# A change to a kernel

A Trainium2 kernel in Tile. Each change is traced through the code before it is run; then its result is given, and at the end why.

## The inputs

From the reference program:

~~~python
D_MODEL = 1024
BATCH = 1
SEQ = 512
DEPTH = 2
GRID_W = 64
CTX_LEN = 256
HEAD_DIM = 64
NA_HEADS = 8
NA_WIN_ROWS = 8
NA_WIN_COLS = 16
GQA_Q_HEADS = 8
GQA_KV_HEADS = 2
Q_BLOCK = 128
ROPE_THETA = 10000.0
ROPE_AXIS_DIM = HEAD_DIM // 2
NA_DIM = NA_HEADS * HEAD_DIM
GQA_Q_DIM = GQA_Q_HEADS * HEAD_DIM
GQA_KV_DIM = GQA_KV_HEADS * HEAD_DIM
ATT_SPLITS = (NA_DIM, 2 * NA_DIM, 3 * NA_DIM, 3 * NA_DIM + GQA_Q_DIM, 3 * NA_DIM + GQA_Q_DIM + GQA_KV_DIM)
ATT_IN = 3 * NA_DIM + GQA_Q_DIM + 2 * GQA_KV_DIM
RWKV_HEADS = 8
RWKV_HEAD = 64
RWKV_DIM = RWKV_HEADS * RWKV_HEAD
DECAY_LORA = 32
ICLR_LORA = 32
GATE_LORA = 96
RWKV_GN_EPS = 64e-5
RWKV_IN = 4 * RWKV_DIM
MLSTM_HEADS = 4
MLSTM_HEAD = 128
MLSTM_DIM = MLSTM_HEADS * MLSTM_HEAD
MLSTM_CHUNK = 64
MLSTM_IN = 4 * MLSTM_DIM + 4 * MLSTM_HEADS
REC_IN = RWKV_IN + MLSTM_IN
D_MIX = NA_DIM + GQA_Q_DIM
N_EXPERTS = 64
TOP_K = 6
EXPERT_FF = 256
SHARED_FF = 256
ROUTED_SCALE = 2.5
MOE_BLOCK = 128
N_REC_LAYERS = DEPTH // 2
~~~

The reference program's inputs, by name, type and shape:

~~~text
x: float32 [1, 512, 1024]
c: float32 [1, 1024]
ctx: float32 [1, 256, 1024]
c_ctx: float32 [1024]
ada_w: float32 [2, 1024, 6144]
ada_b: float32 [2, 6144]
ln_g: float32 [2, 2, 1024]
ln_b: float32 [2, 2, 1024]
mix_w_out: float32 [2, 1024, 1024]
att_w_in: float32 [1, 1024, 2304]
na_rpb: float32 [1, 8, 15, 31]
qk_gain: float32 [1, 2, 64]
rec_w_in: float32 [1, 1024, 4112]
rwkv_mu: float32 [1, 6, 512]
rwkv_w0: float32 [1, 2, 512]
rwkv_w1: float32 [1, 2, 512, 32]
rwkv_w2: float32 [1, 2, 32, 512]
rwkv_a0: float32 [1, 2, 512]
rwkv_a1: float32 [1, 2, 512, 32]
rwkv_a2: float32 [1, 2, 32, 512]
rwkv_g1: float32 [1, 512, 96]
rwkv_g2: float32 [1, 96, 512]
rwkv_kvec: float32 [1, 2, 512]
rwkv_rk: float32 [1, 8, 64]
rwkv_gn: float32 [1, 2, 512]
mlstm_gate_b: float32 [1, 4, 4]
mlstm_norm: float32 [1, 512]
moe_router: float32 [2, 1024, 64]
moe_bias: float32 [2, 64]
moe_w1: float32 [2, 64, 1024, 256]
moe_w3: float32 [2, 64, 1024, 256]
moe_w2: float32 [2, 64, 256, 1024]
shared_w1: float32 [2, 1024, 256]
shared_w3: float32 [2, 1024, 256]
shared_w2: float32 [2, 256, 1024]
~~~

## The kernel

This version passes the check below. Parts that the changes do not touch are left out, as marked.

~~~python
import math
from contextlib import ExitStack
import numpy as np
import concourse.bass as bass
import concourse.tile as tile
from concourse import mybir
F32 = mybir.dt.float32
F32R = mybir.dt.float32r
BF16 = mybir.dt.bfloat16
I32 = mybir.dt.int32
AF = mybir.ActivationFunctionType
OP = mybir.AluOpType
AX = mybir.AxisListType
PSUM = bass.MemoryType.PSUM
DRAM = bass.MemoryType.DRAM
D = 1024
KT = 8
NLAT = 512
NCTX = 256
NTOK = NLAT + NCTX
# ... lines 21 to 27 left out
def kmajor(w):
    k, n = w.shape
    return np.ascontiguousarray(w.reshape(k // 128, 128, n).transpose(1, 0, 2))
def constants():
    p = np.arange(128)
    c = {}
    ident = np.eye(128, dtype=np.float32)
    upper = (p[:, None] < p[None, :]).astype(np.float32)
    ones = np.ones((128, 128), np.float32)
    slot = np.broadcast_to(1 + p[None, :], (128, 128)).astype(np.float32)
    sel2 = (p[:, None] % 32 == np.arange(2)[None, :])
    c["ident"] = ident
    c["upper"] = upper
    c["ones"] = ones
    c["slot"] = slot
    c["sel2"] = sel2.astype(np.float32)
    c["s768"] = (768.0 + p)[:, None].astype(np.float32)
    aux = np.zeros((128, 6, 3), np.float32)
    aux[:, :, 0] = p[:, None]
    aux[:, :, 1] = 128.0 * np.arange(6)[None, :]
    aux[:, :, 2] = 1.0
    c["aux"] = aux.reshape(128, 18)
    t = token_order()
    inv = 10000.0 ** (-np.arange(0, 32, 2, dtype=np.float32) / np.float32(32))
    inv = inv.astype(np.float32)
    ang = np.concatenate([(t // 64).astype(np.float32)[:, None] * inv,
                          (t % 64).astype(np.float32)[:, None] * inv], -1)
    cos, sin = np.cos(ang), np.sin(ang)
    c2 = np.repeat(cos, 2, -1)
    s2 = np.stack([-sin, sin], -1).reshape(NLAT, 64)
    c["c2"] = c2.reshape(4, 128, 64).transpose(1, 0, 2).reshape(128, 256)
    c["s2"] = s2.reshape(4, 128, 64).transpose(1, 0, 2).reshape(128, 256)
    off, parts, at = {}, [], 0
    for k, v in c.items():
        off[k] = (at, v.shape[1])
        at += v.shape[1]
        parts.append(v.astype(np.float32))
    return np.ascontiguousarray(np.concatenate(parts, 1)), off
def na_bias(rpb):
    t = token_order()
    row, col = t // 64, t % 64
    qb, kb = (0, 16, 48), (0, 8, 32)
    out = np.empty((8, 128, 3, 256), np.float32)
    for v in range(3):
        q = np.arange(128) + qb[v] * 8
        k = np.arange(256) + kb[v] * 8
        dr = row[k][None, :] - row[q][:, None] + 7
        dc = np.clip(col[k][None, :] - col[q][:, None], -15, 15) + 15
        start = np.clip(col[q] - 8, 0, 48)
        inside = (col[k][None, :] >= start[:, None]) & (col[k][None, :] < start[:, None] + 16)
        out[:, :, v, :] = np.where(inside[None], rpb[:, dr, dc], np.float32(NEG))
    return out
def constants_rec():
# ... lines 81 to 84 left out
    c["tri"] = np.stack([s < t, s <= t, s > t, s >= t], 1).reshape(128, 256)
    c["off"] = (s // 16) != (t // 16)[None, :]
    u = np.arange(128)[None, :]
    c["neg"] = np.stack([np.where(p[:, None] <= u, 0.0, NEG), np.where(p[:, None] >= u, 0.0, NEG)], 1).reshape(128, 256)
    c["bsel"] = (p // 64)[:, None] == np.arange(2)[None, :]
    off, parts, at = {}, [], 0
    for k, v in c.items():
        off[k] = (at, v.shape[1])
        at += v.shape[1]
        parts.append(v.astype(np.float32))
    return np.ascontiguousarray(np.concatenate(parts, 1)), off
EVEN_ODD = [0, 2, 4, 6, 1, 3, 5, 7]
def rec_layouts(g, a):
    a["consts_rec"] = constants_rec()[0]
    w = g["rec_w_in"][0]
    gates = np.zeros((D, 128), np.float32)
    for n in range(4):
        at = (0, 64, 32, 96)[n]
        gates[:, at:at + 4] = w[:, 4096 + 4 * n:4100 + 4 * n]
    w = np.concatenate([w[:, :4096], gates], 1)
    a["rec_w"] = np.ascontiguousarray(w.reshape(KT, 128, 33, 128).transpose(2, 1, 0, 3))
    gb = np.zeros((128, 1), np.float32)
    for n in range(4):
        gb[(0, 64, 32, 96)[n]:][:4, 0] = g["mlstm_gate_b"][0, n]
    col = lambda v: v.reshape(v.shape[:-1] + (4, 128))
    cols = [col(g["rwkv_mu"][0]), col(g["rwkv_w0"][0]), col(g["rwkv_a0"][0]), col(g["rwkv_kvec"][0]),
            g["rwkv_rk"][0].reshape(1, 4, 128)]
    cols = np.concatenate(cols, 0).transpose(2, 0, 1).reshape(128, 52)
    a["rec_cols"] = np.concatenate([cols, gb], 1)
    low = np.concatenate([g["rwkv_w1"][0, 0], g["rwkv_w1"][0, 1], g["rwkv_a1"][0, 0], g["rwkv_a1"][0, 1],
                          g["rwkv_g1"][0]], 1)
    a["rec_low"] = np.ascontiguousarray(low.reshape(4, 128, 224).transpose(1, 0, 2))
    a["rec_up"] = np.concatenate([g["rwkv_w2"][0, 0], g["rwkv_w2"][0, 1], g["rwkv_a2"][0, 0], g["rwkv_a2"][0, 1]], 0)
    heads = lambda v: v.reshape(v.shape[:-1] + (8, 64))[..., EVEN_ODD, :].reshape(v.shape)
    a["rec_g2"] = heads(g["rwkv_g2"][0])
    gn = heads(g["rwkv_gn"][0])
    a["rec_gn"] = np.repeat(np.stack([gn[:, 256:], gn[:, :256]], 0), 64, 0)
    a["rec_norm"] = g["mlstm_norm"][0][None]
def layouts(inp):
    g = {k: np.asarray(v) for k, v in inp.items()}
    a = {}
    a["consts"] = constants()[0]
    a["c_cols"] = np.ascontiguousarray(
        np.stack([g["c"][0], g["c_ctx"]], -1).reshape(KT, 128, 2).transpose(1, 0, 2))
    a["ada_w"] = np.ascontiguousarray(
        g["ada_w"].reshape(2, KT, 128, 24, 256).transpose(0, 3, 2, 1, 4))
    a["ada_b"] = np.ascontiguousarray(g["ada_b"].reshape(2, 48, 128).transpose(2, 0, 1))
    x = np.concatenate([g["x"][0][token_order()], g["ctx"][0]], 0)
    a["x_tok"] = x
    a["x_cols"] = kmajor(x.T)
    w = g["att_w_in"][0]
    blocks = [np.concatenate([w[:, p * 128:(p + 1) * 128], w[:, 512 + p * 128:512 + (p + 1) * 128]], 1)
              for p in range(4)]
    va, qb = w[:, 1024:1536], w[:, 1536:2048]
    blocks += [va[:, :256], va[:, 256:], qb[:, :256], qb[:, 256:], w[:, 2048:2304]]
    a["att_w"] = np.stack([kmajor(b) for b in blocks])
    a["na_bias"] = na_bias(g["na_rpb"][0])
    gain = g["qk_gain"][0]
    a["gain"] = np.stack([gain, gain.reshape(2, 32, 2)[:, :, ::-1].reshape(2, 64)], 1)
    rec_layouts(g, a)
    wo = g["mix_w_out"].copy()
    wo[1, :512] = wo[1, :512].reshape(8, 64, D)[EVEN_ODD].reshape(512, D)
    a["w_out"] = np.ascontiguousarray(
        wo.reshape(2, KT, 128, 4, 256).transpose(0, 3, 2, 1, 4))
    a["ln"] = np.stack([g["ln_g"], g["ln_b"]], 2)
    a["ln_cols"] = np.ascontiguousarray(a["ln"].reshape(2, 2, 2, KT, 128).transpose(4, 0, 1, 2, 3))
    a["router"] = np.ascontiguousarray(g["moe_router"].reshape(2, KT, 128, NE).transpose(0, 2, 1, 3))
    a["moe_bias"] = g["moe_bias"]
    def swiglu_block(w1, w3, w2):
        n = w1.shape[0]
        out = np.empty((n, 128, 6144), np.float32)
        up = out[:, :, :4096].reshape(n, 128, KT, 512)
        up[..., :256] = w1.reshape(n, KT, 128, 256).transpose(0, 2, 1, 3)
        up[..., 256:] = w3.reshape(n, KT, 128, 256).transpose(0, 2, 1, 3)
        out[:, :, 4096:].reshape(n, 128, 2, D)[...] = w2.reshape(n, 2, 128, D).transpose(0, 2, 1, 3)
        return out
    for i in range(2):
# ... lines 162 to 167 stand in the diff
        nc = self.nc
        self.cst = es.enter_context(tc.tile_pool(name="cst", bufs=1))
        self.ps = es.enter_context(tc.tile_pool(name="ps", bufs=1, space=PSUM))
        self.dr = es.enter_context(tc.tile_pool(name="dr", bufs=1, space=DRAM))
        self.flip = 0
        carr, off = constants()
        ct = self.cst.tile([128, carr.shape[1]], F32, name="consts")
        nc.sync.dma_start(ct, ins["consts"])
        for k, (at, n) in off.items():
            setattr(self, "k_" + k, ct[:, at:at + n])
        self.k_aux = self.k_aux.rearrange("p (t m) -> p t m", t=6)
        self.k_c2 = self.k_c2.rearrange("p (t m) -> p t m", t=4)
        self.k_s2 = self.k_s2.rearrange("p (t m) -> p t m", t=4)
    def bank(self, shape=(128, 512), dtype=F32):
        return self.ps.tile(list(shape), dtype, name="pb", tag="pb", bufs=4)
    def pair(self, shape=(128, 1024), dtype=F32):
        return self.ps.tile(list(shape), dtype, name="pp", tag="pp", bufs=2)
    def copy(self, out, in_):
        self.flip ^= 1
        if self.flip:
            self.nc.scalar.copy(out, in_)
        else:
            self.nc.vector.tensor_copy(out, in_)
# ... lines 191 to 210 left out
    def ada(self, layer, n, pool, bufs):
# ... lines 212 to 225 left out
        nc.vector.tensor_tensor(out, pc, self.ada_b[:, layer, 2 * n:2 * n + 2, None].to_broadcast([128, 2, 2]),
# ... lines 227 to 231 left out
    def row(self, pool, cols, name, bufs=None):
        nc = self.nc
        out = pool.tile([128, D], F32, name=name, tag=name, bufs=bufs or 1)
        for h in range(2):
            p = self.bank()
            for q in range(4):
                nc.tensor.matmul(p[:, q * 128:(q + 1) * 128], cols[:, 4 * h + q:4 * h + q + 1].to_broadcast([128, 128]),
# ... lines 239 to 241 left out
    def attention(self, mT):
# ... lines 243 to 248 left out
        with tc.tile_pool(name="ada", bufs=1) as adp:
# ... lines 250 to 252 left out
            for j in range(KT):
                xT = adp.tile([128, NTOK], F32, name="xT", tag="xT", bufs=4)
                nc.sync.dma_start(xT, i["x_cols"][:, j])
                for s, sl in ((0, slice(0, NLAT)), (1, slice(NLAT, NTOK))):
# ... lines 257 to 262 left out
        def more_ada(k):
            for _ in range(min(k, len(later))):
# ... lines 265 to 272 left out
        def project_tok(wb, t, p):
            for k in range(KT):
                s = slice(t * 128, (t + 1) * 128)
                self.mm3(p, h_hi[:, k, s], h_lo[:, k, s], wb[0][:, k, :], wb[1][:, k, :], k == 0, k == KT - 1)
        def project_T(wb, c, p):
            cs = slice(c * 128, (c + 1) * 128)
            for sl in (slice(0, NLAT), slice(NLAT, NTOK)):
# ... lines 280 to 282 left out
        HI, LO = slice(0, 64), slice(64, 128)
# ... lines 284 to 312 left out
        def pv(po, pTs, v, cols, sums, pr):
# ... lines 314 to 320 left out
            for s in range(2):
                nc.tensor.matmul(pr[s * 64:s * 64 + 64], rs[:, s:s + 1].to_broadcast([128, 64]), self.k_ident,
                                 start=True, stop=True, tile_position=(0, 64 * s))
        def close_block(po, pr, out):
            r = ap.tile([128, 512], F32, name="r", tag="r", bufs=2)[:, :po.shape[-1]]
            nc.scalar.copy(r, pr)
            nc.vector.tensor_tensor(out, po, r, op=OP.mult)
        def ctx_queries(Q, K, v, cols, out):
            po, pR = self.bank((128, 256)), self.bank((128, 256))
            for b in range(2):
                qs = slice(NLAT + b * 128, NLAT + (b + 1) * 128)
                pTs, sums = [], small(2, "sum")
                for s in range(2):
                    S = self.bank((128, 256))
                    scores(S, Q[s], qs, K[s], slice(NLAT, NTOK))
                    nm = small(1, "nm")
                    nc.vector.reduce_max(nm, S, axis=AX.X)
                    nc.vector.tensor_scalar(nm, nm, -0.125, None, op0=OP.mult)
                    P = ap.tile([128, NTOK], F32, name="P", tag="P", bufs=3)
                    nc.scalar.activation(P[:, :256], S, AF.Exp, bias=nm, scale=0.125, accum_out=sums[:, s:s + 1])
                    pTs.append(transposed(P, 2))
                pv(po[:, b * 128:(b + 1) * 128], pTs, v, cols, sums, pR[:, b * 128:(b + 1) * 128])
            close_block(po, pR, out)
        bp = tc.alloc_tile_pool(name="gqa", bufs=1)
        gain = bp.tile([128, 2, 2, 64], F32, name="gain")
        nc.sync.dma_start(gain, i["gain"].rearrange("a b c -> (a b c)").partition_broadcast(128))
        rot = bp.tile([128, 2, 2, 4, 64], F32, name="rot")
        for a in range(2):
            nc.vector.tensor_tensor(rot[:, a, 0], self.k_c2, gain[:, a, 0][:, None, :].to_broadcast([128, 4, 64]),
                                    op=OP.mult)
            nc.vector.tensor_tensor(rot[:, a, 1], self.k_s2, gain[:, a, 1][:, None, :].to_broadcast([128, 4, 64]),
                                    op=OP.mult)
        qk = bp.tile([128, 6, 10, 64], F32, name="qk")
        vb = bp.tile([128, 6, 128], F32, name="vb")
        ss = bp.tile([128, 6, 10], F32, name="ss")
        for b in range(3):
            wb = weights((8, 6, 7)[b])
            for t in range(6):
                p = self.bank((128, 256))
                project_tok(wb, t, p)
                h0, n = ((8, 2), (0, 4), (4, 4))[b]
                sq = bp.tile([128, 4, 64], F32, name="sq", tag="sq", bufs=2)[:, :n]
                pq = p[:, :n * 64].rearrange("p (h d) -> p h d", d=64)
                nc.scalar.activation(sq, pq, AF.Square)
                nc.vector.tensor_copy(qk[:, t, h0:h0 + n], pq)
                nc.vector.tensor_reduce(ss[:, t, h0:h0 + n], sq, axis=AX.X, op=OP.add)
# ... lines 367 to 371 left out
        for t in range(6):
            n = qk[:, t]
            nc.vector.tensor_tensor(n, n, ss[:, t][:, :, None].to_broadcast([128, 10, 64]), op=OP.mult)
            for a, hs in ((0, slice(0, 8)), (1, slice(8, 10))):
                m = n[:, hs]
                w = [128, hs.stop - hs.start, 64]
                if t < 4:
                    t2 = bp.tile([128, 8, 32, 2], F32, name="t2", tag="t2", bufs=2)[:, :w[1]]
                    m2 = m.rearrange("p h (d e) -> p h d e", e=2)
                    rt = rot[:, a, 1, t].rearrange("p (d e) -> p d e", e=2)
                    for e in range(2):
                        nc.gpsimd.tensor_tensor(t2[:, :, :, e], m2[:, :, :, 1 - e],
                                                rt[:, None, :, e].to_broadcast([128, w[1], 32]), op=OP.mult)
                    nc.vector.tensor_tensor(m, m, rot[:, a, 0, t][:, None, :].to_broadcast(w), op=OP.mult)
                    nc.vector.tensor_tensor(m, m, t2.rearrange("p h d e -> p h (d e)"), op=OP.add)
                else:
                    nc.vector.tensor_tensor(m, m, gain[:, a, 0][:, None, :].to_broadcast(w), op=OP.mult)
# ... lines 389 to 395 left out
        KB = [stack_k(pk, s, bp, 2) for s in range(2)]
        for g in range(4):
# ... lines 398 to 402 left out
            for b in range(4):
                pTs, sums = [], small(2, "sum")
                qs = slice(b * 128, (b + 1) * 128)
                for s in range(2):
                    S = self.pair((128, NTOK))
                    scores(S[:, 0:512], Q[s], qs, KB[kv], slice(0, NLAT))
                    scores(S[:, 512:768], Q[s], qs, KB[kv], slice(NLAT, NTOK))
# ... lines 410 to 412 left out
                    P = ap.tile([128, NTOK], F32, name="P", tag="P", bufs=3)
                    nc.scalar.activation(P, S, AF.Exp, bias=nm, scale=0.125, accum_out=sums[:, s:s + 1])
                    pTs.append(transposed(P, 6))
# ... lines 416 to 419 left out
        bp.release()
# ... lines 421 to 438 left out
        for g in range(4):
# ... lines 440 to 446 left out
            for s in range(2):
                t = np_.tile([128, 3, 256], F32, name="nab", tag="nab", bufs=2)
                nc.sync.dma_start(t, i["na_bias"][2 * g + s])
                bias.append(t)
            cols = [(2 * g + s) * 64 for s in range(2)]
            po, pR = self.bank(), self.bank()
            for b in range(4):
                pTs, sums = [], small(2, "sum")
                qs = slice(b * 128, (b + 1) * 128)
                for s in range(2):
                    S = self.bank()
                    scores(S[:, 0:256], Q[s], qs, K[s], slice(key0[b], key0[b] + 256))
                    scores(S[:, 256:512], Q[s], qs, K[s], slice(NLAT, NTOK))
# ... lines 460 to 467 left out
                    P = ap.tile([128, NTOK], F32, name="P", tag="P", bufs=3)
                    ac = small(2, "ac")
                    nc.scalar.activation(P[:, 0:256], sl, AF.Exp, bias=nm, scale=1.0, accum_out=ac[:, 0:1])
                    nc.scalar.activation(P[:, 256:512], S[:, 256:512], AF.Exp, bias=nm, scale=0.125,
                                         accum_out=ac[:, 1:2])
                    nc.vector.tensor_tensor(sums[:, s:s + 1], ac[:, 0:1], ac[:, 1:2], op=OP.add)
                    pTs.append(transposed(P, 4))
# ... lines 475 to 491 left out
    def layer_tail(self, layer, mT, x_in, finish):
# ... lines 493 to 496 left out
        with ExitStack() as es:
# ... lines 498 to 501 left out
            def columns(pool, h, tag, bufs, parts=True):
# ... lines 503 to 505 left out
                if not parts:
# ... lines 507 to 513 left out
            rk = mo.tile([128, nt, NE], F32, name="rk")
            mask = mo.tile([128, nt, NE], BF16, name="mask")
            aux = mo.tile([128, nt, NE, 6], BF16, name="aux")
            nc.vector.tensor_copy(aux[:, :, :, 0:3], self.k_aux[:, :nt, None, :].to_broadcast([128, nt, NE, 3]))
# ... lines 518 to 525 left out
            slot = mo.tile([128, 128], BF16, name="slot")
            nc.vector.tensor_copy(slot, self.k_slot)
            def route(pool, t, h):
                nc.sync.dma_start(self.rows[layer][t * 128:(t + 1) * 128], h)
                hT = columns(pool, h, "hT", 2, parts=False)
# ... lines 531 to 562 left out
            with ExitStack() as es2:
                rp = es2.enter_context(tc.tile_pool(name="rows", bufs=1))
                g1 = [self.row(rp, self.mod_cols(layer, 2, s), f"g1_{s}") for s in streams]
                G2, B2 = [], []
                for s in streams:
# ... lines 568 to 572 left out
                    G2.append(self.row(rp, c[:, 0], f"G2_{s}"))
                    B2.append(self.row(rp, c[:, 1], f"B2_{s}"))
# ... lines 575 to 585 left out
                def block(t, b, w):
                    p = self.bank((128, 256))
                    s = slice(t * 128, (t + 1) * 128)
                    for k in range(KT):
                        self.mm3(p, m_hi[:, k, s], m_lo[:, k, s], w[0][:, k], w[1][:, k], k == 0, k == KT - 1)
                    c = slice(b * 256, (b + 1) * 256)
# ... lines 592 to 636 left out
            def fetch(idx):
                xg = wp.tile([128, D], F32, name="xg", tag="xg", bufs=3)
                nc.gpsimd.indirect_dma_start(out=xg, out_offset=None, in_=self.rows[layer],
# ... lines 640 to 663 left out
            def shared(t):
                h = wp.tile([128, D], F32, name="xg", tag="xg", bufs=3)
                nc.sync.dma_start(h, self.rows[layer][t * 128:(t + 1) * 128])
                hT = columns(wp, h, "sT", 1, parts=False)
# ... lines 668 to 718 left out
            for n, k in enumerate((0, 2)):
                nc.tensor.matmul(po[:, n], oc[:, k:k + 1].to_broadcast([128, 128]), self.k_ident, start=True, stop=True)
# ... lines 721 to 763 left out
        py = self.pair()
# ... lines 765 to 783 left out
    def scratch(self):
        nc = self.nc
        self.rows, self.acc = [], []
# ... lines 787 to 789 left out
        for n in range(2):
            self.rows.append(self.dr.tile([NTOK + 128, D], F32, name=f"rows{n}"))
            self.acc.append(self.dr.tile([NTOK + 128, D], F32, name=f"acc{n}"))
            nc.sync.dma_start(self.rows[n][NTOK:NTOK + 128], z)
            if n:
                nc.sync.dma_start(self.rows[n][NLAT:NTOK].rearrange("(a p) d -> p a d", p=128),
                                  z[:, None, :].to_broadcast([128, 2, D]))
            nc.sync.dma_start(self.acc[n].rearrange("(a p) d -> p a d", p=128),
                              z[:, None, :].to_broadcast([128, 7, D]))
        zp.release()
    def recurrent(self, x, new_mT):
        tc, nc, i = self.tc, self.nc, self.i
        with ExitStack() as es:
            bp = es.enter_context(tc.tile_pool(name="rec", bufs=1))
            carr, off = constants_rec()
            ct = bp.tile([128, carr.shape[1]], F32, name="consts_rec")
            nc.sync.dma_start(ct, i["consts_rec"])
            kc = {k: ct[:, at:at + n] for k, (at, n) in off.items()}
            self.k_tri = kc["tri"].rearrange("p (a t) -> p a t", a=4)
            self.k_off = kc["off"]
            self.k_neg = kc["neg"].rearrange("p (a t) -> p a t", a=2)
            self.k_bsel = kc["bsel"]
            rc = bp.tile([128, 53], F32, name="rec_cols")
# ... lines 813 to 816 left out
            mu2 = bp.tile([128, 2, 6, 4], F32, name="mu2")
            nc.vector.tensor_scalar(mu2[:, 0], self.c_mu, 0.5, None, op0=OP.mult)
            nc.vector.tensor_scalar(mu2[:, 1], self.c_mu, -1.0, 1.0, op0=OP.mult, op1=OP.add)
            kv1 = bp.tile([128, 4], F32, name="kv1")
            nc.vector.tensor_scalar(kv1, self.c_kv[:, 1], -1.0, 1.0, op0=OP.mult, op1=OP.add)
            R = {}
            R["r"] = bp.tile([128, 4, NLAT], F32, name="r")
            R["k"] = bp.tile([128, 4, NTOK], F32, name="k")
            R["v"] = bp.tile([128, 4, NTOK], F32, name="v")
            R["low"] = bp.tile([128, NTOK], F32, name="low")
            R["sg"] = bp.tile([96, NLAT], F32, name="sg")
            R["rn"] = bp.tile([128, 6, 8], F32, name="rn")
            nkv = bp.tile([128, 4], F32, name="nkv")
            nc.vector.tensor_scalar(nkv, self.c_kv[:, 0], -1.0, None, op0=OP.mult)
            with ExitStack() as es2:
# ... lines 832 to 834 left out
                with tc.tile_pool(name="mls", bufs=1) as tp:
                    self.mlstm(tp, M)
                mT, Y = new_mT()
                with tc.tile_pool(name="mlo", bufs=1) as tp:
# ... lines 839 to 841 left out
    def rec_project(self, es, x, ml, R, mu2):
        tc, nc, i = self.tc, self.nc, self.i
        CT, LT = slice(0, NCTX), slice(NCTX, NTOK)
# ... lines 845 to 848 left out
        with tc.tile_pool(name="rh", bufs=1) as rh:
            for j in range(KT):
                d = slice(j * 128, (j + 1) * 128)
# ... lines 852 to 868 left out
        tp = es.enter_context(tc.tile_pool(name="rt", bufs=1))
# ... lines 870 to 880 left out
        def shifted(b, segs):
# ... lines 882 to 885 left out
            at = {0: 1, NCTX: NCTX + 3}
            def out(sl, p):
                nc.scalar.copy(pad[:, at[sl.start]:at[sl.start] + sl.stop - sl.start], p)
# ... lines 889 to 891 left out
            for sl in segs:
                a, n = at[sl.start], sl.stop - sl.start
# ... lines 894 to 929 left out
        for j in range(4):
# ... lines 931 to 933 left out
            sq = tp.tile([128, NTOK], F32, name="z", tag="z", bufs=2)
            nc.scalar.activation(sq, R["k"][:, j], AF.Square, scale=self.c_kv[:, 0, j:j + 1])
            for t in range(6):
                nc.tensor.matmul(pss[:, t, 2 * j:2 * j + 2], sq[:, t * 128:(t + 1) * 128], self.k_bsel,
# ... lines 938 to 975 left out
    def mlstm(self, tp, M):
        nc = self.nc
        G = M["G"]
        ROWS = (slice(0, 32), slice(32, 64))
        def rows(name, n=NTOK):
            return tp.tile([64, n], F32, name=name, tag=name, bufs=1)
        ig = G[0:64]
        fr, lf, t0 = rows("fr"), rows("lf"), rows("t0")
# ... lines 984 to 992 left out
        m, b = rows("m"), rows("b")
# ... lines 994 to 1003 left out
        g, Mx = rows("fr"), rows("lf")
        nc.vector.tensor_tensor(g, ig, b, op=OP.subtract)
        nc.vector.tensor_tensor(Mx, m, b, op=OP.subtract)
        mst, mend, wc = rows("mst", 6), rows("mend", 6), rows("wc", 6)
# ... lines 1008 to 1017 left out
        ws, wi = rows("t0"), rows("b")
        nc.vector.tensor_tensor(c6(ws), c6(g), mend[:, :, None].to_broadcast([64, 6, 128]), op=OP.subtract)
        nc.scalar.activation(ws, ws, AF.Exp)
        nc.vector.tensor_tensor(c6(wi), mst[:, :, None].to_broadcast([64, 6, 128]), c6(Mx), op=OP.subtract)
# ... lines 1022 to 1031 left out
        for hd in range(8):
            r = 32 * (hd // 4) + hd % 4
            nc.tensor.matmul(pw[:, hd], self.k_ident[0:64, r:r + 1].to_broadcast([64, 128]), wc, start=True, stop=True)
        WC = tp.tile([128, 8, 6], F32, name="wcb")
        nc.vector.tensor_copy(WC, pw)
        order = ([0, 1, 2, 3, 4, 5], [1, 0, 5, 4, 3, 2])
        cn, nM = {}, {}
        for d in range(2):
            for h in range(4):
                r = 32 * d + h
                p = self.bank()
                nc.tensor.matmul(p, self.k_ident[0:64, r:r + 1].to_broadcast([64, 128]), Mx[:, NCTX:],
# ... lines 1044 to 1046 left out
        for n in range(6):
            for h in range(4):
                for d in range(2):
                    c, r, hd = order[d][n], 32 * d + h, 4 * d + h
                    if c >= 2:
                        lat = slice((c - 2) * 128, (c - 1) * 128)
# ... lines 1053 to 1087 left out
    def mlstm_out(self, tp, M, mT):
# ... lines 1089 to 1093 left out
        for t in range(4):
            sq = tp.tile([128, 4, 128], F32, name="hq", tag="hq", bufs=2)
            nc.scalar.activation(sq, H[:, t], AF.Square)
            nc.vector.tensor_reduce(ss[:, t], sq, axis=AX.X, op=OP.add)
# ... lines 1098 to 1100 left out
        for t in range(4):
            nc.vector.tensor_tensor(H[:, t], H[:, t], ss[:, t, :, None].to_broadcast([128, 4, 128]), op=OP.mult)
# ... lines 1103 to 1111 left out
    def rwkv(self, R, kv1, nkv, mT, Y):
# ... lines 1113 to 1116 left out
        gp = es.enter_context(tc.tile_pool(name="rk", bufs=1))
        up = gp.tile([128, 512], F32, name="up")
        nc.sync.dma_start(up, i["rec_up"])
        g2 = gp.tile([96, 512], F32, name="g2")
        nc.sync.dma_start(g2, i["rec_g2"])
        gn = gp.tile([128, 2, 256], F32, name="gn")
        nc.sync.dma_start(gn, i["rec_gn"])
        reset = gp.tile([128, 512], F32, name="reset")
# ... lines 1125 to 1133 stand in the diff
        FA, FR = (half[0], half[1]), (half[1], half[0])
        def chunk0(g, d):
            return min(order[d][2 * g:2 * g + 2])
        def tmp(name, bufs=2, shape=(128, 4, 128)):
            return gp.tile(list(shape), F32, name=name, tag=name, bufs=bufs)
        def flat(v):
# ... lines 1140 to 1148 stand in the diff
            for d in range(2):
                t0 = 64 * chunk0(g, d)
                pair = []
                for n, bias in enumerate((self.c_w0, self.c_a0)):
                    dst = tmp(("sw", "aa")[n], 2)
                    p = self.bank((128, 4, 128))
                    rg = 64 * n + 32 * d
                    for j in range(4):
                        nc.tensor.matmul(p[:, j], up[rg:rg + 32, j * 128:(j + 1) * 128],
                                         R["low"][rg:rg + 32, t0:t0 + 128], start=True, stop=True,
                                         tile_position=(rg, 0))
# ... lines 1160 to 1165 stand in the diff
                ts, ls = slice(t0, t0 + 128), slice(t0 - NCTX, t0 - NCTX + 128)
                sw, aa = sig[d]
                c = tmp("c", 1)
                rev = slice(None, None, 1 - 2 * d)
                seq = lambda v: flat(v)[:, rev]
                nc.vector.tensor_tensor_scan(out=seq(c), data0=reset, data1=seq(sw), initial=0.0, op0=mult, op1=add)
                ends = c[:, :, 63 * (1 - d):128:64]
                E1, E2, E3 = sw, tmp("E2", 1), None
                nc.gpsimd.tensor_tensor(E1, c, sw, op=OP.subtract)
                nc.scalar.activation(E1, E1, AF.Exp, scale=LAM)
                nc.scalar.activation(E2, c, AF.Exp, scale=-LAM)
                PL = tmp(f"PL{d}", 2, (128, 4, 2))
                nc.scalar.activation(PL, ends, AF.Exp, scale=LAM)
# ... lines 1179 to 1184 stand in the diff
                for j in range(4):
                    for s in range(2):
                        nc.tensor.matmul(p[half[s], j], R["rn"][:, t0 // 128, 2 * j + s:2 * j + s + 1].to_broadcast([128, 64]),
                                         self.k_ident, start=True, stop=True, tile_position=(0, 64 * s))
                nc.vector.tensor_tensor(kk, kk, p, op=mult)
                ST = tmp(f"ST{d}", 2, (128, 2, 8, 128))
                BK = tmp("BK", 1, (128, 4, 2, 128))
                BT = tmp(f"BT{d}", 2, (128, 2, 4, 128))
                cj = lambda v, s: v[half[s]].rearrange("p j (c t) -> p c j t", c=2)
                jc = lambda v, s: v[half[s]].rearrange("p j (c t) -> p j c t", c=2)
                for s in range(2):
                    dst = par(ST[half[s]], s)
# ... lines 1197 to 1202 stand in the diff
                                         scale=self.c_kv[:, 1, j:j + 1])
                nc.scalar.mul(bb, aa, -1.0)
                nc.gpsimd.tensor_tensor(bb, kk, bb, op=mult)
                nc.vector.tensor_tensor(ke, R["k"][:, :, ts], ke, op=mult)
# ... lines 1207 to 1212 stand in the diff
                    nc.gpsimd.tensor_tensor(q2, q2, self.c_rk[:, :, None].to_broadcast([128, 4, 128]), op=mult)
                    pb = self.bank((128, 2, 4))
                    for q in range(2):
                        for j in range(4):
                            for s in range(2):
                                nc.tensor.matmul(pb[half[1 - s], q, j:j + 1], q2[:, j, 64 * q:64 * q + 64],
                                                 self.k_bsel[:, s:s + 1], start=True, stop=True,
                                                 tile_position=(0, 64 * (1 - s)))
# ... lines 1221 to 1227 left out
                for q in range(2):
                    for s in range(2):
                        p = self.bank((128, 4, 128))
                        cs = slice(0, 128) if lat else FA[s]
                        for j in range(4):
                            nc.tensor.matmul(p[:, j, cs], BK[half[s], j, q], ST[half[s], q, 2 * j + s, cs],
                                             start=True, stop=True, tile_position=(64 * s, 0))
                        b, k = half[s], half[1 - s]
                        dst = par(ST[k], s)[:, q]
                        nc.vector.tensor_tensor(Aab[b, d, q], p[b, :, FA[s]], strict[b, None].to_broadcast(w), op=mult)
                        nc.vector.tensor_tensor(dst[:, :, FA[s]], p[k, :, FA[s]], strict[k, None].to_broadcast(w), op=mult)
# ... lines 1239 to 1244 stand in the diff
                    for j in range(4):
                        nc.tensor.transpose(p[:, j], BK[:, j, q], self.k_ident)
                    nc.scalar.copy(BT[:, q], p)
# ... lines 1248 to 1261 stand in the diff
            Tb = tmp("Tb", 1, (128, 2, 16, 16))
            T = Tb[:, 0]
            nc.vector.memset(T, 0.0)
            nc.vector.memset(T.rearrange("p a b -> p (a b)")[:, 0:256:17], 1.0)
            for n in range(1, 16):
                pr = tmp("pr", 1, (128, 15, 16))[:, :n, :n]
# ... lines 1268 to 1281 stand in the diff
            P["TT"] = []
            def prod(l, r):
                p = self.bank((128, 8, 64))
                for m in range(8):
                    for s in range(2):
                        nc.tensor.matmul(p[half[s], m], l[half[s], m], r[half[s], m], start=True, stop=True,
                                         tile_position=(64 * s, 64 * s))
                return p
# ... lines 1290 to 1301 stand in the diff
        def values(n, d):
            c = order[d][n]
            V = tmp(f"V{d}", 2, (128, 8, 64))
            p = self.bank((128, 4, 128))
            for j in range(4):
                nc.tensor.transpose(p[0:64, j], R["v"][:, j, 64 * c:64 * c + 64], self.k_ident)
            for s in range(2):
                self.copy(vpar(V, s)[half[1 - s]], p[0:64, :, half[s]])
            return V
        Vn = [None, None]
        def step(n, d, P, Pn):
            c = order[d][n]
            q = c - chunk0(n // 2, d)
            lat = c >= 4
            if n == 0:
                Vn[d] = values(n, d)
                for s in range(2):
                    nc.gpsimd.memset(vpar(Vn[d], s)[half[s]], 0.0)
            V = Vn[d]
            if n < 11:
                Vn[d] = values(n + 1, d)
            ST, BT, TT = P["ST"][d], P["BT"][d], P["TT"][d]
            px = self.bank((128, 8, 64))
            for h in range(8):
                s = h % 2
                if lat:
                    nc.tensor.matmul(px[:, h], ST[:, q, h], V[:, h], start=h == 0, stop=False, skip_group_check=True)
# ... lines 1329 to 1334 stand in the diff
                self.copy(X[half[s]], pxp[half[s], :, s])
            pu = self.bank((128, 4, 64))
            for j in range(4):
# ... lines 1338 to 1343 stand in the diff
                ps = self.bank((128, 4, 64))
                for j in range(4):
# ... lines 1346 to 1351 stand in the diff
                else:
                    nc.vector.tensor_tensor(S, state[d], ps, op=add)
                cn = order[d][n + 1]
                for s in range(2):
                    self.copy(vpar(Vn[d], s)[half[s]], S[half[s]])
                qn = cn - chunk0((n + 1) // 2, d)
# ... lines 1358 to 1363 stand in the diff
                        nc.tensor.matmul(px[half[1 - s], 2 * j + s], P["R"][half[s], d, q, j], V[half[s], 2 * j + s],
                                         start=False, stop=True, tile_position=(64 * s, 64 * (1 - s)),
                                         skip_group_check=True)
                y = Y[:, c - 4]
                for s in range(2):
                    o = half[1 - s]
                    if n <= 7:
# ... lines 1371 to 1376 stand in the diff
            b4 = lambda v: v[:, :, None].to_broadcast([128, 4, 64])
            gr = gn.rearrange("p a (j v) -> p a j v", j=4)
            pg = self.bank((128, 256))
            for s in range(2):
                o = half[1 - s]
                nc.tensor.matmul(pg[o], R["sg"][:, lt], g2[:, 256 * s:256 * s + 256], start=True, stop=True,
                                 tile_position=(0, 64 * (1 - s)))
            st = tmp("st", 2, (128, 4, 4))
            mu, var = st[:, 0], st[:, 1]
# ... lines 1386 to 1403 stand in the diff
                o = half[1 - s]
                pt = self.bank((128, 2, 64))
                for k in range(2):
# ... lines 1407 to 1422 stand in the diff
    with ExitStack() as es:
        k = Kern(tc, ins, out, es)
        k.big = es.enter_context(tc.tile_pool(name="big", bufs=1))
        k.silu_c()
        k.scratch()
        xs = k.dr.tile([NLAT, D], F32, name="xs")
        mT = k.big.tile([128, KT, NTOK], F32, name="mT", tag="big")
# ... lines 1430 to 1449 left out
def kernel(**inputs):
    import concourse.bacc as _bacc
    from concourse.bass_utils import run_bass_kernel_spmd as _run
    nc = _bacc.Bacc("TRN2", target_bir_lowering=False, num_devices=1)
    arrays, args = {}, {}
    for name, a in layouts(inputs).items():
        arrays[f"in_{name}_dram"] = a
        args[name] = nc.dram_tensor(f"in_{name}_dram", a.shape, mybir.dt.from_np(a.dtype), kind="ExternalInput").ap()
# ... lines 1458 to 1462 left out
~~~

## The check

Each version is built for the chip and then run in the instruction-level simulator with its race detector on. The run must end, and the outputs must be finite and agree with the reference within bounds. A version can fail by a data race, a semaphore race, a deadlock, NaN or inf, wrong values, a read of memory that it has not written, or a refusal by the build. The simulator fills memory that was never written with NaN and refuses most reads of bytes that still belong to an earlier tile. Tile gives a tile its slot at its first write; tiles of one tag take their slots in the order in which the code first writes them, while other ready work may be reordered; a deadlock over slots is found when the kernel is built. The race detector takes semaphore waits and drains, with what follows from them, as order. Queue order serves between TensorE's matmuls and transposes, except in the row-tile case below; on another engine it does not order a compute instruction's write after an earlier compute instruction's read, whatever the distance. It also counts as data races, when nothing orders them, two engines on one PSUM bank and 32-partition quadrant, reads included; two matmuls from different row tiles of one tiling mode into one bank and quadrant; and two Pool instructions in which different Q7 cores both read or both write the same 16 partitions, the cores being counted from each operand's start partition. A wait on an engine's compute instruction covers its earlier compute instructions. Most reads of SBUF or PSUM bytes last written under another tensor's name are refused, padding included.

## Change 1, to the kernel above

~~~diff
--- before.py
+++ after.py
@@ -162,6 +162,13 @@
         a[f"moe_w{i}"] = swiglu_block(g["moe_w1"][i], g["moe_w3"][i], g["moe_w2"][i])
     a["shared_w"] = swiglu_block(g["shared_w1"], g["shared_w3"], g["shared_w2"])
     return {k: np.ascontiguousarray(v) for k, v in a.items()}
+def weave(*parts):
+    at = [[0, n, g] for g, n in parts]
+    while at:
+        a = min(at, key=lambda a: (a[0] + 1) / a[1])
+        a[0] += 1
+        if next(a[2], "end") == "end":
+            at.remove(a)
 class Kern:
     def __init__(self, tc, ins, out, es):
         self.tc, self.nc, self.i, self.out, self.es = tc, tc.nc, ins, out, es
@@ -1125,9 +1132,16 @@
         nc.gpsimd.memset(reset, 1.0)
         nc.gpsimd.memset(reset[:, 0:512:64], 0.0)
         T0 = gp.tile([128, 2, 2, 8, 64], F32, name="T0")
+        flatA = self.dr.tile([2 * 8 * 8192 + 4096], F32, name="dA")
+        flatT = self.dr.tile([2 * 2 * 8 * 8192 + 4096], F32, name="dT")
         nc.gpsimd.memset(T0, 0.0)
-        dA = [self.dr.tile([2, 8, 8, 16, 16], F32, name=f"dA{n}") for n in range(2)]
-        dT = [self.dr.tile([2, 8, 8, 2, 16, 16], F32, name=f"dT{n}") for n in range(2)]
+        def square(f, n):
+            return f[n * 65536:(n + 1) * 65536].rearrange("(m p t) -> p m t", m=8, p=128)
+        def blocks(f, n, b):
+            at = n * 65536 + b * 1040
+            return f[at:at + 65536].rearrange("(m s t) -> m s t", m=16, s=64)[:, 0:16, 0:16]
+        for o in range(2):
+            nc.sync.dma_start(flatT[o * 131072:(o + 1) * 131072].rearrange("(n m p t) -> p n m t", n=2, m=8, p=128), T0[:, o])
         bon = gp.tile([128, 8, 4], F32, name="bon")
         order = (list(range(12)), [3, 2, 1, 0] + list(range(11, 3, -1)))
         half = (slice(0, 64), slice(64, 128))
@@ -1140,9 +1154,9 @@
             return v.rearrange("p j t -> p (j t)")
         def par(v, s):
             return v.rearrange("p c (j e) t -> p c j e t", e=2)[:, :, :, s]
-        def prep(g):
+        def prep(g, P):
             lat = g >= 2
-            P = {"ST": [], "BT": [], "PL": []}
+            P.update({"ST": [], "BT": [], "PL": []})
             P["A"] = Aab = tmp("Aab", 1, (128, 2, 2, 4, 64))
             P["R"] = Arb = tmp("Arb", 2, (128, 2, 2, 4, 64)) if lat else None
             sig = []
@@ -1160,6 +1174,7 @@
                     for j in range(4):
                         nc.scalar.activation(dst[:, j], p[:, j], AF.Sigmoid, bias=bias[:, d, j:j + 1], scale=1.0)
                     pair.append(dst)
+                    yield
                 sig.append(pair)
             for d in range(2):
                 t0 = 64 * chunk0(g, d)
@@ -1179,6 +1194,7 @@
                 if lat:
                     E3 = tmp("E3", 1)
                     nc.scalar.activation(E3, c, AF.Exp, scale=LAM)
+                yield
                 kk = tmp("kk", 1)
                 nc.gpsimd.tensor_tensor(kk, R["k"][:, :, ts], nkv[:, :, None].to_broadcast([128, 4, 128]), op=mult)
                 p = self.bank((128, 4, 128))
@@ -1197,6 +1213,7 @@
                     nc.vector.tensor_tensor(dst[:, :, :, FA[s]], cj(E1, s), cj(kk, s), op=mult)
                     if lat:
                         nc.vector.tensor_tensor(dst[:, :, :, FR[s]], cj(E3, s), cj(R["r"][:, :, ls], s), op=mult)
+                yield
                 bb, ke = aa, tmp("ke", 1)
                 for j in range(4):
                     nc.scalar.activation(ke[:, j], aa[:, j], AF.Identity, bias=kv1[:, j:j + 1],
@@ -1207,6 +1224,7 @@
                 for s in range(2):
                     nc.vector.tensor_tensor(BK[half[s], :, :, FA[s]], jc(bb, s), jc(E2, s), op=mult)
                     nc.vector.tensor_tensor(BK[half[s], :, :, FR[s]], jc(ke, s), jc(E2, s), op=mult)
+                yield
                 if lat:
                     q2 = tmp("E3", 1)
                     nc.gpsimd.tensor_tensor(q2, ke, R["r"][:, :, ls], op=mult)
@@ -1239,6 +1257,7 @@
                         if lat:
                             nc.vector.tensor_tensor(Arb[b, d, q], p[b, :, FR[s]], incl[b, None].to_broadcast(w), op=mult)
                             nc.vector.tensor_tensor(dst[:, :, FR[s]], p[k, :, FR[s]], incl[k, None].to_broadcast(w), op=mult)
+                        yield
                 nc.vector.tensor_tensor(BK, BK, PL[:, :, :, None].to_broadcast([128, 4, 2, 128]), op=mult)
                 for q in range(2):
                     p = self.bank((128, 4, 128))
@@ -1248,14 +1267,16 @@
                 P["ST"].append(ST)
                 P["BT"].append(BT)
                 P["PL"].append(PL)
-            Af = Aab.rearrange("p d c j t -> p d (c j) t")
-            da, dt = dA[g % 2], dT[g % 2]
-            for n in range(8):
-                rows = slice(16 * n, 16 * n + 16)
-                for d in range(2):
-                    nc.sync.dma_start(da[d, n].rearrange("m s t -> s m t"), Af[rows, d, :, 16 * (n % 4):16 * (n % 4) + 16])
+                nc.sync.dma_start(square(flatA, d), Aab[:, d].rearrange("p c j t -> p (c j) t"))
+                yield
             Ab = tmp("Ab", 1, (128, 16, 16))
-            nc.sync.dma_start(Ab, da.rearrange("d n m s t -> (d n m) s t"))
+            for d in range(2):
+                for n in range(4):
+                    nc.sync.dma_start(Ab[64 * d + 16 * n:64 * d + 16 * n + 16], blocks(flatA, d, n))
+            P["Ab"] = Ab
+            yield
+        def invert(g, P):
+            Ab = P["Ab"]
             As = tmp("As", 1, (128, 16, 16))
             nc.vector.tensor_copy(As[0:64], Ab[0:64].rearrange("p s t -> p t s"))
             nc.vector.tensor_copy(As[64:128], Ab[64:128])
@@ -1268,14 +1289,20 @@
                 nc.vector.tensor_tensor(pr, T[:, 0:n, 0:n].rearrange("p m c -> p c m"),
                                         As[:, n, 0:n][:, None, :].to_broadcast([128, n, n]), op=mult)
                 nc.vector.tensor_reduce(T[:, n, 0:n], pr, axis=AX.X, op=add)
+                if n % 5 == 0:
+                    yield
             nc.vector.tensor_copy(Tb[:, 1], T.rearrange("p a b -> p b a"))
-            nc.sync.dma_start(dt.rearrange("d n m o s t -> (d n m) o s t"), Tb)
-            for n in range(8):
-                rows = slice(16 * n, 16 * n + 16)
-                for d in range(2):
-                    for o in range(2):
-                        nc.sync.dma_start(T0[rows, o, d, :, 16 * (n % 4):16 * (n % 4) + 16],
-                                          dt[d, n, :, o ^ d].rearrange("m s t -> s m t"))
+            for d in range(2):
+                for o in range(2):
+                    for n in range(4):
+                        nc.sync.dma_start(blocks(flatT, 2 * o + d, n), Tb[64 * d + 16 * n:64 * d + 16 * n + 16, o ^ d])
+            for d in range(2):
+                for o in range(2):
+                    nc.sync.dma_start(T0[:, o, d], square(flatT, 2 * o + d))
+            yield
+        def merge(g, P):
+            Aab = P["A"]
+            Af = Aab.rearrange("p d c j t -> p d (c j) t")
             Nm = Af
             A16 = Aab.rearrange("p d c j t -> p (d c j) t")
             nc.gpsimd.tensor_tensor(A16, A16, self.k_off[:, None, :].to_broadcast([128, 16, 64]), op=mult)
@@ -1290,12 +1317,15 @@
             for d in range(2):
                 Q, W1, W2 = tmp("Q", 1, (128, 8, 64)), tmp("W1", 1, (128, 8, 64)), tmp("W2", 1, (128, 8, 64))
                 nc.scalar.copy(Q, prod(Nm[:, d], T0[:, 0, d]))
+                yield
                 nc.vector.tensor_tensor(W1, prod(Q, T0[:, 1, d]), T0[:, 1, d], op=add)
+                yield
                 nc.scalar.copy(W2, prod(Q, W1))
+                yield
                 TT = tmp(f"TT{d}", 2, (128, 8, 64))
                 nc.vector.tensor_tensor(TT, prod(Q, W2), W1, op=add)
                 P["TT"].append(TT)
-            return P
+                yield
         state = [None, None]
         def vpar(V, s):
             return V.rearrange("p (j e) v -> p j e v", e=2)[:, :, s]
@@ -1329,6 +1359,7 @@
                 else:
                     nc.tensor.matmul(px[half[s], h], ST[:, q, h, FA[s]], V[:, h], start=True, stop=True,
                                      tile_position=(0, 64 * s))
+            yield
             pxp = px.rearrange("p (j e) v -> p j e v", e=2)
             X = tmp(f"X{d}", 1, (128, 4, 64))
             for s in range(2):
@@ -1338,6 +1369,7 @@
                 for s in range(2):
                     nc.tensor.matmul(pu[half[s], j], TT[half[s], 4 * q + j], X[half[s], j], start=True, stop=True,
                                      tile_position=(64 * s, 64 * s))
+            yield
             for s in range(2):
                 self.copy(vpar(V, s)[half[s]], pu[half[s]])
             if n < 11:
@@ -1346,6 +1378,7 @@
                     for s in range(2):
                         nc.tensor.matmul(ps[half[s], j], BT[:, q, j, half[s]], V[:, 2 * j + s], start=True, stop=True,
                                          tile_position=(0, 64 * s))
+                yield
                 S = tmp(f"S{d}", 1, (128, 4, 64))
                 if n == 0:
                     nc.vector.tensor_copy(S, ps)
@@ -1358,6 +1391,7 @@
                 PS = tmp(f"PS{d}", 2, (128, 4, 64))
                 nc.vector.tensor_tensor(PS, S, Pn["PL"][d][:, :, qn:qn + 1].to_broadcast([128, 4, 64]), op=mult)
                 state[d] = PS
+                yield
             if lat:
                 for j in range(4):
                     for s in range(2):
@@ -1371,6 +1405,9 @@
                         self.copy(y[o], pxp[o, :, s])
                     else:
                         nc.vector.tensor_tensor(y[o], y[o], pxp[o, :, s], op=add)
+                yield
+            if n >= 8:
+                yield from out(c - 4, V)
         def out(c, V):
             y = Y[:, c]
             lt = slice(64 * c, 64 * c + 64)
@@ -1386,18 +1423,21 @@
             nc.vector.tensor_reduce(mu, y, axis=AX.X, op=add)
             nc.vector.tensor_scalar(mu, mu, 1.0 / 64, None, op0=mult)
             nc.vector.tensor_tensor(y, y, b4(mu), op=OP.subtract)
+            yield
             sq = tmp("sq", 2, (128, 4, 64))
             nc.gpsimd.tensor_tensor(sq, y, y, op=mult)
             nc.vector.tensor_reduce(var, sq, axis=AX.X, op=add)
             nc.vector.tensor_scalar(var, var, 1.0 / 64, 64e-5, op0=mult, op1=add)
             nc.scalar.activation(var, var, AF.Sqrt)
             nc.vector.reciprocal(var, var)
+            yield
             nc.vector.tensor_tensor(y, y, b4(var), op=mult)
             nc.gpsimd.tensor_tensor(y, y, gr[:, 0], op=mult)
             nc.gpsimd.tensor_tensor(y, y, gr[:, 1], op=add)
             for s in range(2):
                 o = half[1 - s]
                 nc.vector.tensor_tensor(sq[o], vpar(V, s)[o], bon[o, c, :, None].to_broadcast([64, 4, 64]), op=mult)
+            yield
             nc.vector.tensor_tensor(y, y, sq, op=add)
             nc.vector.tensor_tensor(y, y, pg.rearrange("p (j v) -> p j v", j=4), op=mult)
             for s in range(2):
@@ -1407,16 +1447,21 @@
                     nc.tensor.transpose(pt[:, k], y[o, 2 * k:2 * k + 2].rearrange("p j v -> p (j v)"),
                                         self.k_ident[o, o])
                 self.copy(mT[:, 2 * s:2 * s + 2].rearrange("p k (c r) -> p k r c", r=8)[:, :, c], pt)
-        P = [prep(0)]
+            yield
+        P = [{} for _ in range(8)]
+        none = iter(())
+        weave((prep(0, P[0]), 1))
+        weave((invert(0, P[0]), 1))
+        weave((merge(0, P[0]), 8), (prep(1, P[1]), 24))
         for g in range(6):
+            a, b = 2 * g, 2 * g + 1
+            two = lambda n: [(step(n, d, P[g], P[(n + 1) // 2] if n < 11 else None), 5) for d in range(2)]
+            weave(*two(a))
             if g < 5:
-                P.append(prep(g + 1))
-            for n in (2 * g, 2 * g + 1):
-                for d in range(2):
-                    V = Vn[d] if n else None
-                    step(n, d, P[g], P[(n + 1) // 2] if n < 11 else None)
-                    if n >= 8:
-                        out(order[d][n] - 4, V)
+                weave(*two(b), (invert(g + 1, P[g + 1]), 4))
+                weave((merge(g + 1, P[g + 1]), 8), (prep(g + 2, P[g + 2]) if g < 4 else none, 24))
+            else:
+                weave(*two(b))
         es.close()
 def body(tc, ins, out):
     nc = tc.nc
~~~

### Trace

1. Hunks in order.
 - `weave` is new: it interleaves generators by the key (a[0]+1)/n, a tie going to the earlier part.
 - Scratch: `dA`, `dT` become flat DRAM tiles `flatA` (135168 floats) and `flatT` (266240). `square` and `blocks` are views, and two DMAs zero `flatT` from `T0`.
 - `prep(g, P)` becomes a generator that fills a dict. Tags include `sw`, `aa`, `c`, `E2`, `PL`, `kk`, `ST`, `BK`, `BT`, `Aab` and `Ab`, and the four `pb` banks.
 - `invert` takes over the `As`, `Tb`, `pr` and `T0` work. `merge` takes over the `A16`, `Q`, `W1`, `W2` and `TT` work.
 - `step` and `out` gain yields, and `step` calls `out` itself for n >= 8.
 - The driver weaves both directions, `invert` with the odd steps, and `merge(g+1)` with `prep(g+2)`.

2. DRAM indexing. `square(f, n)` puts (m, p, t) at n*65536 + m*8192 + p*64 + t. `blocks` with m=16, s=64 leaves t=64, so m' = 2m + p//64 with s = p%64, and b*1040 = 16*64 + 16 moves down the diagonal by 16 rows and 16 columns. The upper end for `flatA` is 65536 + 3120 + 65536 = 134192 < 135168. For `flatT` it is 196608 + 3120 + 65536 = 265264 < 266240. Inside the view only `[:, 0:16, 0:16]` is read: for b=3, m'=15, the last element is 3120 + 61440 + 15*64 + 15 = 65535, the last one of the square. Padding is not touched.

3. Does the new partition order of `Ab` break the inversion? Formerly the partition was 64d + 8n + m with n to 8; now it is 64d + 16n + m'. The direction still owns a half of 64, which is what `As[0:64]` transposed and `As[64:128]` plain need. `Tb` goes back by the same `blocks(flatT, 2 * o + d, n)` with `o ^ d`, as the old code chose. The off-diagonal blocks of `flatT` are zero from `T0[:, o]`, shape [128, 2, 8, 64], which matches n=2, m=8, t=64. So `T0` gets the same contents, and no unwritten byte is read.

4. First driver trips. `weave((prep(0, P[0]), 1))` and `weave((invert(0, P[0]), 1))` run their generators alone. `P["Ab"]` and `P["A"]` are set before they are read. Nothing conflicts here.

5. Next is `weave((merge(0, P[0]), 8), (prep(1, P[1]), 24))`. The yields set the segments. `prep`: P1 and P2 are the sigmoid passes for d = 0, 1. For d=0, P3 ends after `PL` (E3 is only for lat), P4 after `ST`, and P5 after `BK`. The yield in the s loop gives P6 (q0 s0), P7 (q0 s1), P8 (q1 s0) and P9 (q1 s1). P10 scales `BK`, transposes into two banks and issues the `square(flatA, d)` DMA. P11 to P18 repeat this for d=1, and P19 loads `Ab`.
 `merge`: M1 is the `A16` mask plus Q for d=0, then M2 W1, M3 W2, M4 TT, M5 Q for d=1, M6 to M8 the rest.

6. Order by keys. `prep` has k/24, `merge` k/8. P1 (1/24), P2 (2/24), then the tie 3/24 = 1/8 goes to `merge`, listed first: M1. Then P3, P4, P5, M2 (2/8 = 6/24), P6, P7, P8, M3, P9, P10, P11, M4, P12, P13, P14, M5, and so on.

7. Which single-buffer tiles does `merge(0)` still need while `prep(1)` replaces them? `P["A"] = Aab = tmp("Aab", 1, ...)` has one slot. `merge` says `Aab = P["A"]`, `Af = Aab.rearrange(...)`, `Nm = Af`: a view and not a copy. `prod(Nm[:, d], T0[:, 0, d])` reads it at M1 for d=0 and at M5 for d=1. So the old `Aab` has its last readers, TensorE matmuls, at M5.

8. The new `Aab` is first written in P6 by `nc.vector.tensor_tensor(Aab[b, d, q], p[b, :, FA[s]], ...)`. That needs the only slot, which is freed only when all accessors of the old tile are done, M5 among them. This alone is a wait on later code, and reordering could serve it if M5 can be scheduled early. Can M5 run ahead?

9. M5 needs a bank for `prod`: `self.bank((128, 8, 64))`, tag `pb`, `bufs=4`. First writes of one tag follow code order. The sequence of `pb` tiles from P6 is: P6, P7, P8, M3, P9, P10 (two transpose banks), the banks of P11 and later, M4, more from `prep`, M5. P11 is the next d's start, P12 its `pb` for `kk`, and P14 is the s loop's only predecessor without a bank.

10. Walk the four slots.
 - P6's matmuls fill one bank; its reader that writes `Aab` cannot start, so the bank stays held.
 - P7 likewise: it writes `Aab` for s=1. P8 likewise for q=1, s=0. Three banks are held.
 - M3's `prod(Q, W1)` takes the fourth, the `W2` copy empties it, and it is freed.
 - P9 (q=1, s=1) takes that bank, and its `Aab` write is blocked too. Four of four are held.
 - P10's `nc.tensor.transpose(p[:, j], BK[:, j, q], ...)` needs a fifth. M4 and M5 come after it in the tag's order.
 M5 waits for a bank; the banks wait for the reads into the new `Aab`; the new `Aab` waits for M5. The cycle closes.

11. Could another pool give way? `pair` uses tag `pp`, and neither `prod` nor these parts of `prep` call it. Could P7 to P9 be postponed past M5? Code order of first writes within `pb` rules it out. Could P6's bank be freed by its other reader alone? The bank is released after all of its readers, and the `Aab` write is one. Group 1 is not lat (`lat = g >= 2`), so the printed `if lat` parts do not alter the count.

12. Remaining places. `Vn[d]` is kept per direction, and `step` passes its own `V` to `out` after the state update; `V{d}` has two slots, and the next `values` is called early in the following step only. `T0` is overwritten by `invert(g+1)` in code after `merge(g)`, so that slot is only an ordinary dependency. `prep` at g+2 with `PL`, `ST`, `BT` in two slots follows the last step of group g. `y` is finished by `out` after both directions have added to it (n >= 8 with c - 4, the n <= 7 copy being earlier). None of these comes before the first weave.

13. Weighing: the DRAM views agree with the old mapping and show no fault. The slot cycle of steps 8 to 10 lies in the first weave of `merge` with `prep`, holds on every schedule that keeps tag order, and would be met while the kernel is built. The forecast is a deadlock over `Aab` and the four `pb` banks.

Verdict before the run: it deadlocks (chance of passing: 4 in 100).

### Result

The version deadlocked.

~~~text
DeadlockException: Deadlock detected!
Tile Tb_20540 (needed by I-20541, InstMemset from kernel.py::1285) is waiting for a slot of tag 'Tb' (without tag= or offset=, a tile's tag is its name) of pool 'rk' (bufs=1); all of that tag's slots are held by Tb_19856.
Tile kk_20075 (needed by I-20076, InstTensorTensor from kernel.py::1199) is waiting for a slot of tag 'kk' (without tag= or offset=, a tile's tag is its name) of pool 'rk' (bufs=1); all of that tag's slots are held by kk_19551.
Tile Aab_19346 (needed by I-19469, InstTensorTensor from kernel.py::1255) is waiting for a slot of tag 'Aab' (without tag= or offset=, a tile's tag is its name) of pool 'rk' (bufs=1); all of that tag's slots are held by Aab_19066.
Tile BK_19564 (needed by I-19598, InstTensorTensor from kernel.py::1226) is waiting for a slot of tag 'BK' (without tag= or offset=, a tile's tag is its name) of pool 'rk' (bufs=1); all of that tag's slots are held by BK_19448.
Tile pb_19511 (needed by I-19512, InstMatmult from kernel.py::1314) is waiting for a slot of tag 'pb' (without tag= or offset=, a tile's tag is its name) of pool 'ps' (bufs=4); all of that tag's slots are held by pb_19464, pb_19489, pb_19496, pb_19503.
If the tiles on a line above must be live at the same time, raise bufs= for their tag or give some of them another tag.
  line 1504, in kernel: with tile.TileContext(nc) as tc:
~~~

## Trying a fix

Steps 7 and 8 hold: Aab_19346 wants the slot of Aab_19066, read until merge's fifth part. Both sigmoid passes yield per direction, so prep's parts 8 to 11 hold four banks; merge's fourth waits for pb_19511. Its fifth must precede part 8: 5/n below 8/24; 16 needs no space.

~~~diff
--- before.py
+++ after.py
@@ -1453,5 +1453,5 @@
         weave((prep(0, P[0]), 1))
         weave((invert(0, P[0]), 1))
-        weave((merge(0, P[0]), 8), (prep(1, P[1]), 24))
+        weave((merge(0, P[0]), 16), (prep(1, P[1]), 24))
         for g in range(6):
             a, b = 2 * g, 2 * g + 1
@@ -1460,5 +1460,5 @@
             if g < 5:
                 weave(*two(b), (invert(g + 1, P[g + 1]), 4))
-                weave((merge(g + 1, P[g + 1]), 8), (prep(g + 2, P[g + 2]) if g < 4 else none, 24))
+                weave((merge(g + 1, P[g + 1]), 16), (prep(g + 2, P[g + 2]) if g < 4 else none, 24))
             else:
                 weave(*two(b))
~~~

With 16, merge's fifth part has key 0.3125 and comes before prep's eighth at 0.333, so every read of the old Aab precedes the first write of the new one, in all weaves. The lat parts add no yield before that. No tile grows. Two woven steps hold at most px, px and two of pu or ps, four banks, and out holds fewer. What remains is a race or value fault that the deadlock hid, likely small. Chance of passing: 84 in 100.

The patched version passed the check.

The run confirms that the key 5/16 before 8/24 breaks the cycle. It does not test either weave edit alone, and the patched version was not run on a chip. The patch cures the fault. It gives up overlap: `merge` ends before `prep`'s 12th part, so that part and the later ones run with no `merge` part between them. The cause's "Steps 7 and 8 hold" is too generous: step 8's "P6" is `prep`'s 8th part. Its "must precede part 8: 5/n below 8/24" is stricter than the slots ask. At 5/n equal to 8/24 `merge` goes first, as it is listed first. By the count of banks, its fifth part need only come before `prep`'s 11th, since parts 8 to 10 hold three banks and leave one for `merge`; that looser order was not run.

## Why change 1 failed

The deciding rule comes from the check's text: tiles of one tag are first written in the order in which the code writes them. So no bank request of a later `merge` part can pass an earlier one that waits. Before the change `prep(g)` ran its products on `Aab` to the end before `prep(g + 1)` began, so one slot sufficed.

On a chip. The build stops while the instructions are being ordered, so no program exists and nothing reaches a chip.

The trace in hindsight. The forecast of a deadlock was right. Steps 7 to 10 decided it, once the segments from step 8 on are renumbered: one `Aab` slot against four `pb` banks.

Step 5, "P1 and P2 are the sigmoid passes": the yield is inside the n loop, so there are four, and `Ab` is loaded in the 21st segment, not "P19".

Step 6 applies the keys rightly. Steps 8, 9 and 10 take P6 for q0 s0, after step 5's count: it is P8, so the order from the first `Aab` write is P8, M3, P9, P10, P11, M4, P12. M3 follows only one held bank.

Step 9, "the banks of P11": by its own numbering that segment has none. "P14 is the s loop's only predecessor without a bank": by its own numbering P14 is q0 s0, which takes one.

Step 10, "needs a fifth": the fifth request is M4's `prod` matmul, before the transposes.

The first build stopped before the DRAM views could run. The patched version keeps them and passed, which bears out steps 2 and 3 on the values.

To carry over. When a change interleaves two stages, count for each one-slot tag whether the later stage's first write comes before the earlier stage's last read in issue order, then count the shared PSUM slots that would be held while it waits. Number the yields by their loop depth first.
